# A change to a kernel

A Trainium2 kernel in Tile. Each change is traced through the code before it is run; then its result is given, and at the end why.

## The inputs

From the reference program:

~~~python
D_MODEL = 1024
BATCH = 1
SEQ = 256
DEPTH = 2
EPS = 1e-6
HG_HEADS = 4
HG_HEAD_DIM = 128
HG_DIM = HG_HEADS * HG_HEAD_DIM
GLA_HEADS = 4
GLA_DK = 64
GLA_DV = 128
GLA_KDIM = GLA_HEADS * GLA_DK
GLA_VDIM = GLA_HEADS * GLA_DV
GLA_RANK = 16
GLA_TAU = 16.0
LA_CHUNK = 64
NSA_HEADS = 8
NSA_KV_GROUPS = 2
NSA_REP = NSA_HEADS // NSA_KV_GROUPS
NSA_DH = 64
NSA_DIM = NSA_HEADS * NSA_DH
NSA_KV_DIM = NSA_KV_GROUPS * NSA_DH
CMP_STRIDE = 16
CMP_BLK = 2 * CMP_STRIDE
CMP_HID = 128
SLC_BLK = 64
N_SEL = 16
WIN = 512
Q_BLOCK = 128
ROPE_THETA = 500000.0
ROT_DIM = NSA_DH // 4
N_BRANCH = 3
FF_DIM = ((8 * D_MODEL // 3 + 255) // 256) * 256
IN_SPLITS = (HG_DIM, HG_DIM, HG_DIM, HG_DIM,
             GLA_KDIM, GLA_KDIM, GLA_VDIM, GLA_RANK, GLA_VDIM,
             NSA_DIM, NSA_KV_DIM, NSA_KV_DIM, NSA_KV_DIM, NSA_KV_DIM, NSA_KV_DIM, NSA_KV_DIM,
             3 * NSA_HEADS,
             N_BRANCH * D_MODEL)
IN_COLS = sum(IN_SPLITS)
CHUNK = 64
N_ODD = DEPTH // 2
def setup_inputs(seed=0):
    out = dict(first_inputs(seed))
    for name, value in second_inputs(seed + 1).items():
        if name != "x":
            out[name + "_2"] = value
    return out
def setup_inputs(seed=0):
    import zlib
    import numpy as np
    out = dict(_drawn_inputs(seed))
    spreads = {}
    factors = {'hg_lb': 2.908,
     'hg_norm_g': 4.204,
     'gla_norm_g': 3.474,
     'cmp_pos_k': 22.271,
     'pool_scale_2': 3.583,
     'rel_bias_2': 4.864,
     'ssm_conv_b_2': 5.849,
     'ssm_D_2': 3.702,
     'ssm_norm_w_2': 3.419,
     'moe_b_group_2': 17.644,
     'moe_b_expert_2': 22.626,
     'cmp_pos_v': 2.886,
     'norm2_g': 3.132}
    for name, (base, spread) in spreads.items():
        noise = np.random.default_rng([zlib.crc32(name.encode()), seed]).standard_normal(out[name].shape)
        drawn = base * np.exp(spread * noise) if base else spread * noise
        out[name] = __import__('jax').numpy.asarray(drawn.astype(out[name].dtype))
    for name, factor in factors.items():
        out[name] = (out[name] * factor).astype(out[name].dtype)
    return out
~~~

## The kernel

This version passes the check below. Parts that the changes do not touch are left out, as marked.

~~~python
from contextlib import ExitStack
import numpy as np
import concourse.bass as bass
import concourse.tile as tile
from concourse import mybir
from concourse._compat import with_exitstack
F32 = mybir.dt.float32
F32R = mybir.dt.float32r
BF16 = mybir.dt.bfloat16
U8 = mybir.dt.uint8
RATE, ARATE = 1.0, 0.7
AHK = 2
LATE = (("hf0", "hf1", "small"), ("hf0", "hf1"), ("q0",), (("dt",), ("b", 0)))
# ... lines 14 to 16 left out
OP = mybir.AluOpType
AX = mybir.AxisListType
PSUM = bass.MemoryType.PSUM
D = 1024
T = 256
KC = 8
FF = 2816
NEG = -1.0e30
# ... lines 25 to 33 stand in the diff
    o, d = 0, {}
    for n, w in items:
        d[n] = (o, w)
        o += w
    return d, o
_COFF, _CW = _offsets(_CONST)
_CR = _COFF["masks"][0]
def _constants():
    c = np.zeros((128, _CW), np.float32)
    def put(n, a):
        o, w = _COFF[n]
# ... lines 45 to 51 stand in the diff
    u, t = i[:, None], i[None, :]
    expo, masks = [], []
    for h in (64, 32, 16, 8, 4, 2, 1):
        mid = (t // (2 * h)) * 2 * h + h
# ... lines 56 to 62 left out
    put("expo", np.stack(expo, 1).astype(np.float32))
    put("masks", np.stack(masks, 1).astype(np.float32))
# ... lines 65 to 71 left out
    put("rope", rot.T)
    inv = np.float32(500000.0) ** (-np.arange(0, 16, 2, dtype=np.float32) / np.float32(16))
    ang = np.arange(256, dtype=np.float32)[None, :] * inv.astype(np.float32)[:, None]
    cos = np.ones((128, 256), np.float32)
# ... lines 76 to 80 left out
    put("cos", cos)
    put("sin", sin)
    put("causal", np.where(i[None, :] <= i[:, None], 0.0, NEG))
    put("chunk", np.where(i[None, :] // 64 <= (127 - i[:, None]) // 64, 0.0, NEG))
    n = np.arange(15)
    tt = np.arange(2)[None, :, None] * 128 + i[:, None, None]
    put("cmp_mask", np.where(n[None, None, :] * 16 + 31 <= tt, 0.0, NEG).astype(np.float32))
    put("cmp_ok", (tt[:, :, 0] >= 31).astype(np.float32))
    pool = np.zeros((128, 4, 384), np.float32)
    for g, w in enumerate((2, 4, 8, 16)):
        full = np.zeros((256, 256), np.float32)
        for tq in range(256):
            lo = max(0, tq - w + 1)
            full[lo:tq + 1, tq] = np.float32(1.0) / np.float32(min(tq + 1, w))
            full[tq, tq] -= 1.0
        pool[:, g, 0:256] = full[0:128]
        pool[:, g, 256:384] = full[128:256, 128:256]
    put("pool", pool)
# ... lines 99 to 104 stand in the diff
_VEC = [
    ("norm1_g", 16), ("norm2_g", 16), ("hg_lb", 8), ("hg_norm_g", 8), ("gla_norm_g", 8), ("final_norm_g", 8),
    ("c_2", 8), ("ada_b_2", 96), ("norm1_w_2", 16), ("norm2_w_2", 16), ("pool_scale_2", 4),
    ("ssm_conv_w_2", 128), ("ssm_conv_b_2", 32), ("ssm_norm_w_2", 16), ("final_norm_w_2", 8), ("ssm_D_2", 16),
# ... lines 109 to 113 left out
def _pack(inputs):
    v = np.zeros((128, _VW), np.float32)
    def put(n, a):
        o, w = _VOFF[n]
        v[:, o:o + w] = a
    for n, _ in _VEC:
        if n == "ssm_D_2":
            a = np.repeat(np.asarray(inputs[n]).reshape(-1), 64)
        elif n in ("pos_k", "pos_v"):
            a = np.asarray(inputs["cmp_" + n])
            put(n, a.reshape(2, 16, 128).transpose(2, 0, 1).reshape(128, 32))
            continue
        elif n == "moe_shift_b":
            a = np.asarray(inputs["ada_b_2"]).reshape(2, 6, 128, 8)[:, 3]
            put(n, a.transpose(1, 0, 2).reshape(128, 16))
# ... lines 129 to 131 left out
        put(n, a.reshape(-1, 128).T)
    mb = np.concatenate([np.asarray(inputs["moe_b_group_2"]).reshape(2, 4),
                         np.asarray(inputs["moe_b_expert_2"]).reshape(2, 32)], 1)
    row = np.concatenate([np.asarray(inputs["ssm_dt_bias_2"]).reshape(-1),
                          np.asarray(inputs["ssm_A_log_2"]).reshape(-1), mb.reshape(-1)])[None]
# ... lines 137 to 142 left out
def kernel_body(ctx: ExitStack, tc: tile.TileContext, A, out, parts=None, taps=None):
# ... lines 144 to 146 left out
    const = ctx.enter_context(tc.tile_pool(name="const", bufs=1))
    res = ctx.enter_context(tc.tile_pool(name="res", bufs=1))
    wr = ctx.enter_context(tc.tile_pool(name="wr", bufs=5))
    ws = ctx.enter_context(tc.tile_pool(name="ws", bufs=4))
    t4 = ctx.enter_context(tc.tile_pool(name="t4", bufs=20))
    t2 = ctx.enter_context(tc.tile_pool(name="t2", bufs=8))
    t1 = ctx.enter_context(tc.tile_pool(name="t1", bufs=10))
# ... lines 154 to 158 left out
    def T4(dt=F32, name="t4"):
        return t4.tile([128, 1024], dt, tag="t4", name=name)
    def T2(dt=F32, name="t2"):
        return t2.tile([128, 512], dt, tag="t2", name=name)
    def T1(dt=F32, name="t1"):
        return t1.tile([128, 256], dt, tag="t1", name=name)
    def PM():
        return pm.tile([128, 512], F32, tag="pm", name="pm")
    def PA():
        return pa.tile([128, 512], F32, tag="pa", name="pa")
    V, S, G, P = nc.vector, nc.scalar, nc.gpsimd, nc.tensor
    lut, turns = {"set": None}, {}
    SETS = {AF.Exp: (6, 0), AF.Ln: (6,), AF.Tanh: (0, 18), AF.Silu: (18,)}
# ... lines 172 to 184 left out
    def act(o, i, func, **kw):
        sets = SETS.get(func)
        if sets is None:
            return S.activation(o, i, func, **kw)
        if lut["set"] not in sets:
            use_tables(sets[0])
        t = turn_of()
        ins = S.activation(o, i, func, **kw)
        if t[0]:
            behind(ins.ins, [t[0]])
        t[1].append(ins.ins)
        return ins
    cst = const.tile([128, _CR], F32, name="cst")
    vec = const.tile([128, _VW], F32, name="vec")
    row = const.tile([128, _RW], F32, name="row")
    def C(n):
        o, w = _COFF[n]
        return cst[:, o:o + w]
    def C2(n, w):
        o, _ = _COFF[n]
        return cst[:, o:o + w]
    def VC(n, j=0, w=None):
        o, ww = _VOFF[n]
        return vec[:, o + j:o + (ww if w is None else j + w)]
# ... lines 209 to 215 stand in the diff
    for c in range(2):
        nc.sync.dma_start(xt[c], xin[:, c, :])
    use_tables(6)
    nc.scalar.dma_start(vec, A["vec"])
    nc.gpsimd.dma_start(row, A["row"].to_broadcast([128, _RW]))
    plan = []
    at = {"load": 0, "split": 0, "take": 0}
    live, raws = {}, {}
    def split(src, hi, lo):
        act(hi, src, AF.Copy)
        V.tensor_tensor(lo, src, hi.bitcast(F32), op=OP.subtract)
# ... lines 227 to 236 left out
    def emit_split(i):
        key, kc, n, _ = plan[i]
# ... lines 239 to 243 left out
        for k0 in range(0, kc, step):
            m = min(step, kc - k0)
            hi, lo = (ws.tile([128, 1024], F32R, tag=nm, name=nm)[:, 0:m * n].rearrange("p (k n) -> p k n", k=m) for nm in ("whi", "wlo"))
            split(r[:, k0:k0 + m, :], hi, lo)
            pieces.append((k0, m, hi, lo))
# ... lines 249 to 430 left out
    def mm3(ps, lh, rh, n, start=True, stop=True):
        total = 3 * n
        i = 0
        for a, b in ((0, 0), (0, 1), (1, 0)):
            for k in range(n):
                P.matmul(ps, lh(k)[a], rh(k)[b], start=(start and i == 0), stop=(stop and i == total - 1),
                         skip_group_check=True)
# ... lines 438 to 441 left out
        for q, (k0, m, hi, lo) in enumerate(w):
# ... lines 443 to 453 left out
    def prod_early(jobs, w, x, cost=0.0):
        first = True
        for p in range(2):
            for k0, m, *parts in w:
                for k in range(m):
                    for o, f in jobs:
                        lhsT, rhs = f(parts[p][:, k, :], x(k0 + k)[0])
                        P.matmul(o, lhsT, rhs, start=first, stop=False, skip_group_check=True)
                        first = False
        for q, (k0, m, hi, lo) in enumerate(w):
            for o, f in jobs:
                for k in range(m):
                    lhsT, rhs = f(hi[:, k, :], x(k0 + k)[1])
                    P.matmul(o, lhsT, rhs, start=False, stop=(q == len(w) - 1 and k == m - 1), skip_group_check=True)
            if cost:
                tick(cost * m)
    def cm_jobs(ps, n=2):
        return [(ps[:, i * 256:i * 256 + 256], lambda w, x, i=i: (w[:, i * 128:i * 128 + 128], x)) for i in range(n)]
    def cm2(w, h, early=False):
        ps = PM()
        (prod_early if early else prod)(cm_jobs(ps), w, h, cost=0.33)
        return ps
    def cm_small(w, h, n):
        ps = PM()
# ... lines 478 to 480 left out
        ps = PM()
        prod([(ps[:, t * 256:t * 256 + 256], lambda w, x, t=t: (x[:, t * 128:t * 128 + 128], w)) for t in range(2)], w, h, cost=0.33)
        return ps
    def rstd_tok(ps, n, scale):
        r, v, t = (t1.tile([128, 8], F32, tag="rtok", name=nm, bufs=8)[:, 0:n] for nm in ("rtok", "rv", "rt"))
        act(r, ps, AF.Ln, bias=eps[:, 0:1], scale=scale)
        act(r, r, AF.Exp, scale=-0.5)
        V.tensor_scalar(v, ps, scale, EPS, op0=OP.mult, op1=OP.add)
        newton(r, v, t)
        return r
    def newton(r, v, t):
        V.tensor_tensor(t, v, r, op=OP.mult)
        V.scalar_tensor_tensor(t, t, -0.5, r, op0=OP.mult, op1=OP.mult)
        V.scalar_tensor_tensor(r, t, 1.5, r, op0=OP.add, op1=OP.mult)
    def spread(r, n):
        ps = PA()
# ... lines 497 to 505 stand in the diff
            self.ps, self.g, self.sq = None, g, []
            use_tables(6)
        def add(self, j):
            sq = T2(name="sq")
            act(sq, flat(x[:, 2 * j:2 * j + 2, :]), AF.Square)
            self.sq += [(0, 2 * j + i, sq[:, i * 256:i * 256 + 256]) for i in range(2)]
            if self.g is not None:
                sq = T2(name="sq")
                for i in range(2):
                    act(sq[:, i * 256:i * 256 + 256], x[:, 2 * j + i, :], AF.Square, scale=self.g[:, 2 * j + i:2 * j + i + 1])
                    self.sq.append((256, 2 * j + i, sq[:, i * 256:i * 256 + 256]))
        def sums(self):
            if self.ps is None:
                self.ps = PA()
            for c, k, sq in self.sq:
                q = k % 4 * 32
                P.matmul(self.ps[q:q + 32, c:c + 256], ones[:, 0:32], sq, start=(k < 4 and c == 0), stop=(k >= 4), skip_group_check=True)
            self.sq = []
        def finish(self):
            self.sums()
            n = 256 if self.g is None else 512
            s = T2(name="nsum")[:, 0:n]
            act(s, self.ps[:, 0:n], AF.Copy)
            self.ps = PA()
            for i in range(n // 128):
                P.matmul(self.ps[:, i:i + 1], s[:, i * 128:i * 128 + 128], C("quads"))
        def tok(self):
            self.finish()
            return rstd_tok(self.ps[:, 0:2], 2, 1.0 / D)
        def all(self):
            return spread(self.tok(), 2)
        def twice(self):
            self.finish()
            r, v, t = (t1.tile([128, 8], F32, tag="rtok", name=nm, bufs=8)[:, 0:4] for nm in ("rtok", "rv", "rt"))
            V.tensor_scalar(v[:, 0:2], self.ps[:, 0:2], 1.0 / D, EPS, op0=OP.mult, op1=OP.add)
            V.tensor_scalar(t[:, 0:2], v[:, 0:2], EPS, None, op0=OP.mult)
            V.scalar_tensor_tensor(v[:, 2:4], self.ps[:, 2:4], 1.0 / D, t[:, 0:2], op0=OP.mult, op1=OP.add)
            act(r, v, AF.Ln)
# ... lines 544 to 546 left out
    class Gained:
        def __init__(self, g):
            self.g, self.hs = g, [[v3(T4(F32R, name="h_hl")) for _ in range(2)] for _ in range(2)]
        def add(self, j):
            for k in (2 * j, 2 * j + 1):
                hi, lo = self(k)
# ... lines 553 to 556 left out
    def norm_h(r, gcol, shift=None, mid=None):
        hs = [[v3(T4(F32R, name="h_hl")) for _ in range(2)] for _ in range(2)]
        hf = [T1(name="h") for _ in range(KC)]
        for k, h in enumerate(hf):
            hi = hs[k // 4][0][:, k % 4, :]
# ... lines 562 to 568 left out
        for k, h in enumerate(hf):
            hi, lo = hs[k // 4][0][:, k % 4, :], hs[k // 4][1][:, k % 4, :]
# ... lines 571 to 575 left out
    def gates_silu(dst_ap, ps_ap, n):
        th = T2(name="th")[:, 0:n]
        act(th, ps_ap, AF.Tanh, scale=0.5)
        V.scalar_tensor_tensor(dst_ap, th, 1.0, ps_ap, op0=OP.add, op1=OP.mult)
    def flat(ap):
        return ap.rearrange("p a t -> p (a t)")
    def v3(tl, n=4):
        return tl.rearrange("p (a t) -> p a t", a=n)
# ... lines 584 to 588 left out
    eps = const.tile([128, 1], F32, name="eps")
    V.memset(eps, EPS)
    ssq = t1.tile([128, 8], F32, tag="rtok", name="ssq", bufs=8)[:, 0:2]
    for c in range(2):
        act(T4(name="xsq"), xt[c], AF.Square, accum_out=ssq[:, c:c + 1])
    r_in = rstd_tok(ssq, 2, 1.0 / D)
    h_in = Gained(VC("norm1_g", 0, 8)) if "a0" in parts else None
    for k in range(0, KC, 2):
        ps = PA()
        for kk in range(2):
            for c in range(2):
                P.transpose(ps[:, kk * 256 + c * 128:kk * 256 + c * 128 + 128], xt[c][:, (k + kk) * 128:(k + kk) * 128 + 128], ident)
        if k < 4:
            V.tensor_copy(flat(x[:, k:k + 2, :]), ps)
        else:
            act(flat(x[:, k:k + 2, :]), ps, AF.Copy)
# ... lines 605 to 608 left out
    tmpc = [T4(name="tmpc") for _ in range(3)]
    mo, eo = _COFF["masks"][0], _COFF["expo"][0]
    nc.gpsimd.dma_start(tmpc[0][:, 0:704], A["consts"][:, mo:mo + 704])
    nc.gpsimd.dma_start(tmpc[1], A["consts"][:, eo:eo + 1024])
    nc.gpsimd.dma_start(tmpc[2][:, 0:128], A["consts"][:, eo + 1024:eo + 1152])
    masks_u = const.tile([128, 448], U8, name="masks_u")
    G.tensor_copy(masks_u, tmpc[0][:, 0:448])
# ... lines 616 to 621 stand in the diff
    ident_b = const.tile([128, 128], BF16, name="ident_b")
    G.tensor_copy(ident_b, ident)
    count_b = const.tile([128, 2, 128], BF16, name="count_b")
    G.tensor_copy(count_b[:, 0, :], C("tris"))
    G.memset(count_b[:, 1, :], 1.0)
    causal_b = const.tile([128, 128], BF16, name="causal_b")
    G.tensor_copy(causal_b, tmpc[0][:, 448:576])
    chunk_b = const.tile([128, 128], BF16, name="chunk_b")
    G.tensor_copy(chunk_b, tmpc[0][:, 576:704])
    cact = const.tile([128, 8], F32, name="cact")
    mods = {l: res.tile([128, 48], F32, name=f"mod{l}") for l in range(2) if f"b{l}" in parts}
    moe_shift = {l: res.tile([128, 8], F32, name=f"mshift{l}") for l in mods}
    def ada_start():
        cc = VC("c_2")
        act(cact, cc, AF.Tanh, scale=0.5)
        V.scalar_tensor_tensor(cact, cact, 1.0, cc, op0=OP.add, op1=OP.mult)
        V.tensor_scalar(cact, cact, 0.5, None, op0=OP.mult)
    accs = []
    def ada_v(l, g, r):
        acc = T1(name="aacc")
        V.tensor_scalar(acc, r[:, 0, :], cact[:, 0:1], None, op0=OP.mult)
        for k in range(1, KC):
            V.scalar_tensor_tensor(acc, r[:, k, :], cact[:, k:k + 1], acc, op0=OP.mult, op1=OP.add)
            if k % 2:
                yield 0.7
        accs.append((l, g, acc))
        if g % 4 == 3 or g == 23:
            some = list(accs)
            accs.clear()
            ps = PA()
            for q, (_, _, acc) in enumerate(some):
                P.matmul(ps[q * 32:q * 32 + 32, 0:256], ones[:, 0:32], acc, start=True, stop=True, skip_group_check=True)
            n = len(some)
            sm = T1(name="asum")
            act(sm[0:n * 32, :], ps[0:n * 32, 0:256], AF.Copy)
# ... lines 657 to 665 stand in the diff
                V.tensor_tensor(cut.rearrange("p (q k) -> p q k", k=8), sm.rearrange("p (q k) -> p q k", k=8), C("fold").unsqueeze(2).to_broadcast([128, 32, 8]), op=OP.mult)
                V.tensor_reduce(m, cut.rearrange("p (q k) -> p k q", k=8), axis=AX.X, op=OP.add)
                V.tensor_tensor(m, m, VC("moe_shift_b", l * 8, 8), op=OP.add)
            yield 0.3
    def shifted(out, keys, shift, name, vector=False):
        for key in keys:
            r = raws[key]
            w = r.shape[2]
            m = min(w, 128)
            if vector:
                acc = T1(name="sacc")[:, 0:w]
# ... lines 677 to 680 left out
            for i in range(w // m):
                if vector:
                    P.matmul(ps[0:m, i:i + 1], acc[:, i * m:i * m + m], ones[:, 0:1])
                for k in range(0 if vector else KC):
                    P.matmul(ps[0:m, i:i + 1], r[:, k, i * m:i * m + m], shift[:, k:k + 1], start=(k == 0), stop=(k == KC - 1), skip_group_check=True)
            out[key] = res.tile([128, 2], F32, name=f"{name}{len(out)}")
            V.tensor_copy(out[key][0:m, 0:w // m], ps[0:m, 0:w // m])
    def late(ps, r, bias):
        t, o = T2(name="late"), T2(name="lateb")
        V.tensor_tensor(v3(t, 2), v3(ps, 2), r.unsqueeze(1).to_broadcast([128, 2, 256]), op=OP.mult)
        for i in range(2):
            act(o[:, i * 256:i * 256 + 256], t[:, i * 256:i * 256 + 256], AF.Identity, bias=bias[:, i:i + 1])
# ... lines 693 to 695 left out
        V.scalar_tensor_tensor(g, mod[:, off:off + 8], 1.0, VC(wname, l * 8, 8), op0=OP.add, op1=OP.mult)
        return g
    def gated_attention(cs, hpc, q, k, lg_hi, lg_lo, v, ob):
        dk = 128 // hpc
# ... lines 700 to 705 stand in the diff
            return [a[:, :, j * 128:j * 128 + 128] for j in range(4)] + [b[:, :, j * 128:j * 128 + 128] for j in range(3)]
        for c in cs:
            ex = [T4(name="ex") for _ in range(2)]
            for half in range(2):
                for tt in range(2):
                    ps = PA()
                    o = half * (512 + tt * 128)
                    for i, lg in enumerate((lg_hi, lg_lo)):
                        P.matmul(ps, lg[:, tt, c * 128:c * 128 + 128], expo_r[:, o:o + 512], start=(i == 0), stop=(i == 1))
                    act(ex[half][:, tt * 512:tt * 512 + 512], ps, AF.Exp)
# ... lines 716 to 735 stand in the diff
                    P.matmul(ps[:, ts], k[pr, c, ts], q[pr, c, ts])
                P.matmul(ps[:, 256:384], suf[pr], pre[pr])
# ... lines 738 to 757 stand in the diff
                act(ob[:, H, :], po[:, 0:256], AF.Copy)
                yield 0.6
    def head_norm(lanes, gname, l, ob):
        for g in lanes:
            yield from g
        ps = PA()
        for i in range(2):
# ... lines 765 to 776 stand in the diff
            yield 0.8
    def zipped(*gens):
        gens = list(gens)
        while gens:
            for g in list(gens):
                try:
                    yield next(g)
                except StopIteration:
                    gens.remove(g)
    def softmax_rows(ps_ap, p_ap, scale_ap):
        st = t1.tile([128, 4], F32, tag="st", name="st", bufs=12)
        V.tensor_reduce(st[:, 0:1], ps_ap, axis=AX.X, op=OP.max, negate=True)
        act(p_ap, ps_ap, AF.Exp, bias=st[:, 0:1], accum_out=st[:, 1:2])
# ... lines 790 to 793 left out
    lbv = const.tile([128, 4, 5], F32, name="lbv")
    dl = lbv[:, :, 0]
    def lower_bounds():
        lb0, lb1 = VC("hg_lb", 0, 4), VC("hg_lb", 4, 4)
        tc.keep_in_program_order(V.tensor_tensor(dl, lb1, lb0, op=OP.subtract))
        act(lbv[:, :, 1], dl, AF.Abs)
        act(lbv[:, :, 1], lbv[:, :, 1], AF.Exp, scale=-1.0)
        act(lbv[:, :, 1], lbv[:, :, 1], AF.Ln, bias=1.0)
        V.scalar_tensor_tensor(lbv[:, :, 2], dl, 0.0, lbv[:, :, 1], op0=OP.min, op1=OP.subtract)
        V.tensor_tensor(lbv[:, :, 3], lbv[:, :, 2], dl, op=OP.subtract)
        act(lbv[:, :, 4], lbv[:, :, 3], AF.Exp)
        V.tensor_scalar(lbv[:, :, 4], lbv[:, :, 4], 0.5, None, op0=OP.mult)
    LOGLB, HALF1MLB = lbv[:, :, 2], lbv[:, :, 4]
    def rope(ps_ap, dst, n, sc):
        raw = T2(name="rraw")[:, 0:n * 256]
        act(raw, ps_ap, AF.Copy, scale=sc)
        pr = PA()
        for i in range(n):
            P.matmul(pr[:, i * 256:i * 256 + 256], C("rope"), raw[:, i * 256:i * 256 + 256])
        tmp = v3(T2(name="rtmp")[:, 0:n * 256], n)
        V.tensor_tensor(tmp, v3(pr[:, 0:n * 256], n), C("sin").unsqueeze(1).to_broadcast([128, n, 256]), op=OP.mult)
        d3 = v3(dst, n)
        V.tensor_tensor(d3, v3(raw, n), C("cos").unsqueeze(1).to_broadcast([128, n, 256]), op=OP.mult)
        V.tensor_tensor(d3, d3, tmp, op=OP.add)
    def compress(src, pos, w1, w2, name, ret):
# ... lines 819 to 824 left out
        for gg in range(2):
            pr = slice(gg * 64, gg * 64 + 64)
# ... lines 827 to 836 left out
        ps = PA()
# ... lines 838 to 849 left out
        V.tensor_tensor(t, u, u, op=OP.mult)
        V.tensor_scalar(t, t, 0.044715, 1.0, op0=OP.mult, op1=OP.add)
        V.tensor_tensor(t, t, u, op=OP.mult)
        act(t, t, AF.Tanh, scale=0.7978845608028654)
        V.tensor_scalar(t, t, 1.0, 0.5, op0=OP.add, op1=OP.mult)
        V.tensor_tensor(u, t, u, op=OP.mult)
        yield 1.0
        ps3 = PA()
        if name == "k":
            kc = t1.tile([128, 32], F32, tag="kc", name="kc", bufs=1)
            G.memset(kc, 0.0)
            for gg in range(2):
                pr = slice(gg * 64, gg * 64 + 64)
# ... lines 863 to 873 left out
    def nsa(l, qn, nkc, nvc, kv, gt, yn):
# ... lines 875 to 881 left out
        for tt in range(2):
# ... lines 883 to 908 left out
        def cmp_out(r, pcs):
            pos[r] = PM()
            rs = slice(r * 32, r * 32 + 32)
# ... lines 912 to 914 left out
        def scores(r, b):
            pss, ps_ = [PA() for _ in range(2)], []
            for tt in range(2):
                o, n = tt * 128, 128 * (tt + 1)
                for gg in range(2):
                    pr = slice(gg * 64, gg * 64 + 64)
# ... lines 921 to 932 left out
        def turn(ps_):
            ts_ = []
            for p in ps_:
                pt = PA()
                for i in range(3):
                    P.transpose(pt[:, i * 128:i * 128 + 128], p[:, i * 128:i * 128 + 128], ident)
                pts = T2(name="pts")[:, 0:384]
# ... lines 940 to 973 left out
    def block_a(l, r, hx):
# ... lines 975 to 1006 left out
        act(spa, spa, AF.Exp, scale=-1.0)
        act(spa, spa, AF.Ln, bias=1.0)
        V.scalar_tensor_tensor(lfa, hfa, 0.0, spa, op0=OP.min, op1=OP.subtract)
        V.scalar_tensor_tensor(spa, hfa, 0.0, spa, op0=OP.max, op1=OP.add)
        kh = v3(T4(name="kh"))
        act(flat(kh), spa, AF.Exp, scale=-1.0)
# ... lines 1013 to 1031 left out
        for tt in range(2):
# ... lines 1033 to 1036 left out
        ps = PA()
        for tt in range(2):
# ... lines 1039 to 1041 left out
        act(lae, lae, AF.Exp, scale=-1.0)
        act(lae, lae, AF.Ln, bias=1.0)
        V.scalar_tensor_tensor(la, ps, 0.0, lae, op0=OP.min, op1=OP.subtract)
# ... lines 1045 to 1049 left out
        ps = PA()
        for tt in range(2):
# ... lines 1052 to 1064 left out
        for nm, dst, sc in (("gq", qg, 0.125), ("gk", kg, 1.0)):
# ... lines 1066 to 1078 left out
        ps = cm2(W("nc"), h)
# ... lines 1080 to 1082 left out
        for nm, kd, vd in (("ns", nks, vs), ("nw", nkw, vw)):
# ... lines 1084 to 1088 left out
            pt = PA()
# ... lines 1090 to 1112 left out
        for y, on, sg in ((yh, on_h, sgh), (yg, on_g, sgo)):
# ... lines 1114 to 1165 left out
        hx, bias = None, {}
# ... lines 1167 to 1194 left out
    class Tokens:
        def __init__(self, l, mod):
# ... lines 1197 to 1204 left out
            for k in range(KC):
                P.matmul(ps[:, 0:36], shift[:, k:k + 1].to_broadcast([128, 128]), w[:, k, :], start=(k == 0), stop=(k == KC - 1))
            self.bias = t1.tile([128, 36], F32, tag="rbias", name="rbias", bufs=1)
            V.tensor_tensor(self.bias, ps[:, 0:36], ROW("moe_b")[:, l * 36:l * 36 + 36], op=OP.add)
            self.lg, self.xt = None, []
        def turned(self, j):
# ... lines 1211 to 1215 left out
            self.xt.append(T2(name="xt"))
            for tt in range(2):
                d = slice(tt * 256, tt * 256 + 256)
                act(self.xt[j][:, d].rearrange("p (b i a) -> p i b a", b=8, i=2), ps[:, d].rearrange("p (i b a) -> p i b a", i=2, b=8), AF.Copy)
        def logits(self, j):
            if self.lg is None:
                self.lg = PA()
            for k in (2 * j, 2 * j + 1):
                for tt in range(2):
                    P.matmul(self.lg[:, tt * 36:tt * 36 + 36], x[:, k, tt * 128:tt * 128 + 128], self.w[:, k, :], start=(k + tt == 0), stop=(k == KC - 1), skip_group_check=True)
    def out_proj(name, kc, rhs, gate, toks):
# ... lines 1227 to 1239 left out
                V.scalar_tensor_tensor(xs, ps[:, i * 256:i * 256 + 256], gate[:, 2 * g + i:2 * g + i + 1], xs, op0=OP.mult, op1=OP.add)
            nrm.add(g)
        ahead()
        toks.turned(3)
# ... lines 1244 to 1249 stand in the diff
            if i < 4:
                st1[i] = []
                pss = [PA() for _ in range(2)]
                for tt in range(2):
                    o, n = tt * 128, 128 * (tt + 1)
                    for j in range(2):
                        pr = slice(j * 64, j * 64 + 64)
                        P.matmul(pss[j][:, o:o + n], q[pr, i, tt * 128:tt * 128 + 128], k[pr, i, 0:n], start=(tt == 0), stop=False, skip_group_check=True)
                for j in range(2):
                    for tt in range(2):
                        P.matmul(pss[j][:, tt * 256:tt * 256 + 128], ident_b, chunk_b, start=False, stop=True, skip_group_check=True)
                for j in range(2):
                    hd = 2 * i + j
                    p = T2(name="pp")[:, 0:384]
                    for tt in range(2):
                        o, n = tt * 128, 128 * (tt + 1)
                        bias = bias0[:, hd, :] if tt == 0 else bias1[hd // 4][:, hd % 4, :]
                        V.tensor_tensor(p[:, o:o + n], pss[j][:, o:o + n], bias, op=OP.add)
                        softmax_rows(p[:, o:o + n], p[:, o:o + n], None)
                    st1[i].append(p)
                yield 2.0
            if 1 <= i <= 4:
                st2[i - 1] = []
# ... lines 1273 to 1284 stand in the diff
                c = i - 2
                pts = st2.pop(c)
                po = PA()
                for s in range(2):
                    for j in range(2):
                        pr = slice(j * 64, j * 64 + 64)
                        hs = slice((2 * c + j) * 64, (2 * c + j) * 64 + 64)
                        P.matmul(po[pr, s * 128:256], v[:, s, hs], pts[j][:, s * 256:s * 256 + 256 - s * 128], start=(s == 0), stop=(s == 1), skip_group_check=True)
                split(po[:, 0:256], mi[0][1][:, c, :], mi[1][1][:, c, :])
                yield 1.2
    def mix_layer(l, mod, r, after, hx, bias):
        pws = [T4(name="poolc")[:, 0:768].rearrange("p (g t) -> p g t", g=2) for _ in range(2)]
# ... lines 1297 to 1299 left out
        pool_w = T2(name="pool_w").rearrange("p (g d) -> p g d", g=4)
# ... lines 1301 to 1303 left out
        nc.gpsimd.dma_start(bias0, bass.AP(tensor=rel.tensor, offset=129, ap=[[1, 128], [513, 8], [1, 128]]))
        bias1 = [T4(name="bias1").rearrange("p (h s) -> p h s", h=4) for _ in range(2)]
        for i in range(2):
            nc.gpsimd.dma_start(bias1[i], bass.AP(tensor=rel.tensor, offset=1 + i * 4 * 513, ap=[[1, 128], [513, 4], [1, 256]]))
        lates = {}
        if hx:
            r1 = T1(name="r1")
            act(r1, r, AF.Copy)
# ... lines 1312 to 1317 left out
        q, k = v3(T4(name="q")), v3(T4(name="k"))
        u, v = (T4(name=nm).rearrange("p (a t) -> p a t", a=2) for nm in ("u", "v"))
        for g in range(2):
            n = f"q{g}"
            if n in lates:
                ps = late(lates[n], r, bias["mix", n])
            else:
# ... lines 1325 to 1332 stand in the diff
            act(flat(k[:, 2 * g:2 * g + 2, :]), ps, AF.Copy)
        for g in range(2):
            ps = tm2(take("mix", f"v{g}"), h)
            ada_at("mix", f"v{g}")
            act(v[:, :, g * 256:g * 256 + 256], ps.rearrange("p (a t) -> p a t", a=2), AF.Copy)
        mi = [[v3(T4(F32R, name="mi")) for _ in range(2)] for _ in range(2)]
        sides.append(chunk_attention(q, k, v, bias0, bias1, mi))
        weave["rate"] = 2.0
        for g in range(2):
            ps = tm2(take("mix", f"u{g}"), h)
            ada_at("mix", f"u{g}")
            act(u[:, :, g * 256:g * 256 + 256], ps.rearrange("p (a t) -> p a t", a=2), AF.Copy)
        pls = []
        for g in range(4):
            ps = PA()
            P.matmul(ps[:, 0:256], u[:, 0, g * 128:g * 128 + 128], pws[g // 2][:, g % 2, 0:256], start=True, stop=False, skip_group_check=True)
            P.matmul(ps[:, 128:256], u[:, 1, g * 128:g * 128 + 128], pws[g // 2][:, g % 2, 256:384], start=False, stop=True, skip_group_check=True)
            pl = T1(name="pl")
            act(pl, ps[:, 0:256], AF.Copy)
            pls.append(pl)
            tick(0.7)
        for g in range(4):
            ps2 = PA()
            P.matmul(ps2[:, 0:256], pool_w[:, g, :], pls[g])
            po = T1(name="plo")
            V.tensor_scalar(po, ps2[:, 0:256], VC("pool_scale_2", g, 1), None, op0=OP.mult)
            split(po, mi[0][0][:, g, :], mi[1][0][:, g, :])
# ... lines 1360 to 1365 left out
    def ssm_heads(gp, ahl, cb, xs, xd):
        for ch in range(4):
            gi = ch // 2
            cbg = cb[:, gi * 384:gi * 384 + 384]
# ... lines 1370 to 1394 left out
            for s in range(2):
                for j in range(2):
                    pr = slice(j * 64, j * 64 + 64)
# ... lines 1398 to 1406 left out
    def ssm_layer(l, mod, r, hx, bias):
# ... lines 1408 to 1423 left out
        def conv(key, tile0, dst, tanh):
            ps = late(lates[key], r, bias[key]) if key in lates else cm2(take(*key), h, early=(key == ("ssm", "c", 0)))
            pv = ps.rearrange("p (a t) -> p a t", a=2)
# ... lines 1427 to 1440 left out
        ps = PA()
        for tt in range(2):
# ... lines 1443 to 1449 left out
        act(de, de, AF.Exp, scale=-1.0)
        act(na, ROW("ssm_A_log_2"), AF.Exp)
        act(de, de, AF.Ln, bias=1.0)
        V.scalar_tensor_tensor(dt, dt, 0.0, de, op0=OP.max, op1=OP.add)
        V.scalar_tensor_tensor(a, dt, -1.0, na.unsqueeze(1).to_broadcast([128, 2, 32]), op0=OP.mult, op1=OP.mult)
        split(a, ahl[:, 0], ahl[:, 1])
        V.tensor_scalar(dt, dt, 0.5, None, op0=OP.mult)
        cb = []
        for g in range(8):
# ... lines 1459 to 1464 left out
            V.tensor_tensor(d[:, 0:256], ps[:, 0:256], C2("tri", 256), op=OP.mult)
            V.tensor_tensor(d[:, 256:384], ps[:, 256:384], C("tri"), op=OP.mult)
# ... lines 1467 to 1469 left out
        for gp in range(4):
            t = v3(T4(name="xs"))
# ... lines 1472 to 1475 left out
            for tt in range(2):
                ps = PA()
                for c in range(4):
                    P.transpose(ps[:, c * 128:c * 128 + 128], t[:, c, tt * 128:tt * 128 + 128], ident)
                V.tensor_tensor(d[:, tt, :].rearrange("p (h d) -> p h d", h=8), ps.rearrange("p (h d) -> p h d", h=8),
                                dt[:, tt, gp * 8:gp * 8 + 8].unsqueeze(2).to_broadcast([128, 8, 64]), op=OP.mult)
# ... lines 1482 to 1485 left out
        y = [[None] * 4 for _ in range(2)]
        def finish(gp, sz):
            V.scalar_tensor_tensor(flat(sz), flat(xs[gp]), 0.5, flat(sz), op0=OP.mult, op1=OP.mult)
            yield 1.1
            ps = PA()
            for gi in range(2):
# ... lines 1492 to 1502 stand in the diff
            for c in range(4):
                V.scalar_tensor_tensor(sz[:, c, :], sz[:, c, :], VC("ssm_norm_w_2", gp * 4 + c, 1), rs[:, c // 2 * 256:c // 2 * 256 + 256], op0=OP.mult, op1=OP.mult)
            split(flat(sz), flat(y[0][gp]), flat(y[1][gp]))
            yield 2.0
        for gp in range(4):
            sz = v3(T4(name="sz"))
# ... lines 1509 to 1515 left out
    def moe_layer(l, mod, r, toks):
        def R(n, name, dt=F32):
            return t1.tile([128, 2, n], dt, tag=f"r{n}" if dt == F32 else f"b{n}", name=name, bufs=8 if n <= 8 and dt == F32 else 1)
        def b3(ap, n):
            return ap.to_broadcast([128, 2, n])
        lg = R(36, "lg36")
        for tt in range(2):
            V.scalar_tensor_tensor(lg[:, tt, :], toks.lg[:, tt * 36:tt * 36 + 36], r[:, tt:tt + 1], toks.bias, op0=OP.mult, op1=OP.add)
        ht = [[T4(F32R, name="ht") for _ in range(2)] for _ in range(2)]
# ... lines 1525 to 1529 left out
        for j, tt in pieces:
            act(hv(0, j, tt), xv(j, tt), AF.Copy, scale=r[:, tt:tt + 1])
        def first_max(vals, n, desc, dt=F32):
# ... lines 1533 to 1535 left out
            V.tensor_tensor(eq, eq, desc.unsqueeze(1).to_broadcast([128, 2, n]), op=OP.mult)
# ... lines 1537 to 1541 left out
        ps = PA()
# ... lines 1543 to 1550 left out
                V.tensor_tensor(sel[:, tt], C("iota").unsqueeze(1).to_broadcast([128, 4, 128]),
                                slot[:, tt, :].unsqueeze(2).to_broadcast([128, 4, 128]), op=OP.is_equal)
        sel = T4(F32R, name="sel").rearrange("p (a g s) -> p a g s", a=2, g=4)
        select(sel)
        for j, tt in pieces:
# ... lines 1556 to 1558 left out
        V.tensor_tensor(ge, gl, b3(gm, 4), op=OP.subtract)
        act(ge, ge, AF.Exp)
        V.tensor_reduce(gs, ge, axis=AX.X, op=OP.add)
# ... lines 1562 to 1569 left out
        V.scalar_tensor_tensor(es2, oh1, NEG, es, op0=OP.mult, op1=OP.add)
        m2, oh2 = first_max(es2, 8, C("desc8"))
        p2, w1 = R(1, "p2"), R(1, "w1")
        V.tensor_tensor(p2, m2, m1, op=OP.subtract)
        act(p2, p2, AF.Exp)
        V.tensor_scalar(w1, p2, 1.0, None, op0=OP.add)
        V.reciprocal(w1, w1)
        V.tensor_tensor(w1, w1, gval, op=OP.mult)
        V.tensor_tensor(p2, p2, w1, op=OP.mult)
        V.tensor_tensor(oh1, oh1, b3(w1, 8), op=OP.mult)
        V.tensor_tensor(oh2, oh2, b3(p2, 8), op=OP.mult)
        V.tensor_tensor(oh1, oh1, oh2, op=OP.add)
        comb = t1.tile([128, 2, 4, 8], F32, tag="comb", name="comb", bufs=1)
        V.tensor_tensor(comb, oh1.unsqueeze(2).to_broadcast([128, 2, 4, 8]), ohk.unsqueeze(3).to_broadcast([128, 2, 4, 8]), op=OP.mult)
# ... lines 1584 to 1603 left out
        def turn_back(sel):
            selT = T4(F32R, name="selT").rearrange("p (g t) -> p g t", g=4)
            for g0 in range(0, 4, 2):
                pt = PA()
# ... lines 1608 to 1618 left out
        def turned(hd):
            pt = PA()
# ... lines 1621 to 1640 left out
        side, yps, w2s, gates, hds = {}, {}, {}, {}, {}
        later, bias = [], {}
# ... lines 1643 to 1676 left out
        ps = PA()
        for tt in range(2):
# ... lines 1679 to 1684 left out
        def overflow():
            with tc.If(most > 128):
# ... lines 1687 to 1691 left out
                for g in range(4):
# ... lines 1693 to 1702 left out
                    for e in range(8):
                        E = g * 8 + e
                        ps = PM()
                        for k0 in range(0, KC, 4):
# ... lines 1707 to 1709 left out
                            hl = [T4(F32R, name="ohl").rearrange("p (k n) -> p k n", k=4) for _ in range(2)]
# ... lines 1711 to 1716 left out
                        hl = [T4(F32R, name="ohl") for _ in range(2)]
# ... lines 1718 to 1755 left out
    r, h, bias = spread(r_in, 2), h_in, None
    for l in range(2):
        if f"a{l}" in parts:
            nrm, h, bias = block_a(l, r, h)
# ... lines 1760 to 1768 left out
    after = lambda: None
# ... lines 1770 to 1778 left out
    for l in range(2):
        if f"b{l}" in parts:
# ... lines 1781 to 1784 left out
            r, h, bias = moe_layer(l, mod, r, toks)
# ... lines 1786 to 1811 left out
_OUTS = [((1, 256, 1024), "float32")]
# ... lines 1813 to 1817 left out
def kernel(**inputs):
# ... lines 1819 to 1825 left out
    shape, dtype = _OUTS[0]
# ... lines 1827 to 1831 left out
~~~

## The check

Each version is built for the chip and then run in the instruction-level simulator with its race detector on. The run must end, and the outputs must be finite and agree with the reference within bounds. A version can fail by a data race, a semaphore race, a deadlock, NaN or inf, wrong values, a read of memory that it has not written, or a refusal by the build. The simulator fills memory that was never written with NaN and refuses most reads of bytes that still belong to an earlier tile. Tile gives a tile its slot at its first write; tiles of one tag take their slots in the order in which the code first writes them, while other ready work may be reordered; a deadlock over slots is found when the kernel is built.

## Change 1, to the kernel above

~~~diff
--- before.py
+++ after.py
@@ -25,9 +25,9 @@
 OFF = 4096.0
 EPS = 1e-6
 _CONST = [
-    ("ident", 128), ("tri", 128), ("ones", 128), ("flip", 128), ("tris", 128),
+    ("ident", 128), ("tri", 128), ("ones", 128), ("tris", 128),
     ("rope", 128), ("cos", 256), ("sin", 256), ("cmp_mask", 30), ("cmp_ok", 2),
-    ("iota", 128), ("quads", 1), ("fold", 32), ("desc4", 4), ("desc8", 8),
+    ("iota", 128), ("quads", 1), ("fold", 32), ("half", 2), ("desc4", 4), ("desc8", 8),
     ("masks", 7 * 64), ("causal", 128), ("chunk", 128), ("expo", 9 * 128), ("pool", 4 * 384),
 ]
 def _offsets(items):
@@ -45,7 +45,6 @@
         c[: a.shape[0], o:o + w] = a.reshape(a.shape[0], w)
     i = np.arange(128)
     put("ident", np.eye(128))
-    put("flip", np.eye(128)[::-1])
     put("ones", np.ones((128, 128)))
     put("tri", (i[:, None] <= i[None, :]))
     put("tris", (i[:, None] < i[None, :]))
@@ -99,6 +98,7 @@
     put("iota", np.broadcast_to(OFF + i[None, :], (128, 128)).astype(np.float32))
     put("quads", (i % 32 == 0)[:, None])
     put("fold", i[:, None] % 32 == np.arange(32)[None, :])
+    put("half", i[:, None] // 64 == np.arange(2)[None, :])
     put("desc4", np.broadcast_to(4.0 - np.arange(4)[None, :], (128, 4)).astype(np.float32))
     put("desc8", np.broadcast_to(8.0 - np.arange(8)[None, :], (128, 8)).astype(np.float32))
     return c
@@ -209,7 +209,7 @@
     def ROW(n):
         o, w = _ROFF[n]
         return row[:, o:o + w]
-    ident, flip, ones = C("ident"), C("flip"), C("ones")
+    ident, ones = C("ident"), C("ones")
     xin = A["x"].rearrange("b (c p) d -> p (b c) d", p=128)
     xt = [T4(name="xt") for _ in range(2)]
     nc.scalar.dma_start(cst[:, 0:384], A["consts"][:, 0:384])
@@ -497,9 +497,27 @@
         for i in range(n):
             P.matmul(ps[:, i * 128:i * 128 + 128], r[:, i:i + 1].to_broadcast([128, 128]), ident)
         return ps[:, 0:n * 128]
-    def tok_sums(ps, c, sq, start, stop):
-        for tt in range(2):
-            P.matmul(ps[:, c + tt:c + tt + 1], sq[:, tt * 128:tt * 128 + 128], ones[:, 0:1], start=start and tt == 0, stop=stop, skip_group_check=True)
+    def row_sums(ps, q, sq, start=True, stop=True):
+        P.matmul(ps[q * 32:q * 32 + 32, 0:256], ones[:, 0:32], sq, start=start, stop=stop, skip_group_check=True)
+    def rstd_rows(ps, n, scale):
+        m = n * 32
+        hl = T2(F32R, name="rhl")
+        hi, lo = hl[0:m, 0:256], hl[0:m, 256:512]
+        w, r = T2(name="rw"), T1(name="rr")[0:m, :]
+        v, t = w[0:m, 0:256], w[0:m, 256:512]
+        act(r, ps[0:m, 0:256], AF.Ln, bias=eps[0:m, 0:1], scale=scale)
+        act(r, r, AF.Exp, scale=-0.5)
+        V.tensor_scalar(v, ps[0:m, 0:256], scale, EPS, op0=OP.mult, op1=OP.add)
+        newton(r, v, t)
+        split(r, hi, lo)
+        return hi, lo
+    def spread_rows(hl, q0, n=2):
+        ps = PA()
+        m = hl[0].shape[0]
+        for i in range(n):
+            for s in range(2):
+                P.matmul(ps[:, i * 256:i * 256 + 256], picks_r[0:m, q0 + i:q0 + i + 1].to_broadcast([m, 128]), hl[s], start=(s == 0), stop=(s == 1))
+        return ps
     x = res.tile([128, KC, T], F32, name="x")
     class Norm:
         def __init__(self, g=None):
@@ -616,6 +634,8 @@
     expo_r = const.tile([128, 9 * 128], F32R, name="expo_r")
     G.tensor_copy(expo_r[:, 0:1024], tmpc[1])
     G.tensor_copy(expo_r[:, 1024:1152], tmpc[2][:, 0:128])
+    picks_r = const.tile([128, 4], F32R, name="picks_r")
+    G.tensor_copy(picks_r, ident[:, 0:128:32])
     ones_r = const.tile([128, 128], F32R, name="ones_r")
     G.tensor_copy(ones_r, ones)
     tri_r, diag_r = expo_r[:, 1024:1152], expo_r[:, 512:640]
@@ -657,9 +677,9 @@
             yield 0.5
             pt = PA()
             for i in range(2):
-                P.matmul(pt[:, i * 4:i * 4 + n], sm[0:n * 32, i * 128:i * 128 + 128], ident[0:n * 32, 0:n * 32:32])
+                P.transpose(pt[:, i * 128:i * 128 + n * 32], sm[0:n * 32, i * 128:i * 128 + 128], ident[0:n * 32, 0:n * 32])
             c = 2 * some[0][1]
-            V.tensor_tensor(mods[l][:, c:c + 2 * n].rearrange("p (q i) -> p i q", i=2), pt[:, 0:8].rearrange("p (i q) -> p i q", i=2)[:, :, 0:n],
+            V.tensor_tensor(mods[l][:, c:c + 2 * n].rearrange("p (q i) -> p i q", i=2), pt[:, 0:256].rearrange("p (i q r) -> p i q r", i=2, r=32)[:, :, 0:n, 0],
                             VC("ada_b_2", l * 48 + c, 2 * n).rearrange("p (q i) -> p i q", i=2), op=OP.add)
             if c == 24:
                 cut, m = T1(name="acut"), moe_shift[l]
@@ -700,6 +720,8 @@
         HS = (64, 32, 16, 8, 4, 2, 1)
         def side(ap, h, s):
             return ap.rearrange("p a (b r i) -> p a b r i", r=2, i=h)[:, :, :, s, :]
+        def tiles(sc):
+            return sc.rearrange("p (a t) -> p a t", a=2)[:, :, 0:128]
         def levels(ex):
             a = ex[0].rearrange("p (a t) -> p a t", a=2)
             b = ex[1][:, 128:896].rearrange("p (a t) -> p a t", a=2)
@@ -716,20 +738,31 @@
                 yield 1.2
             lv = levels(ex)
             k2, q2 = (a[:, c, :].rearrange("p (a t) -> p a t", a=2) for a in (k, q))
+            if hpc == 2:
+                qm = [T1(name="qm") for _ in range(2)]
+                for j in range(2):
+                    V.tensor_scalar(qm[j], q[:, c, :], C("half")[:, j:j + 1], None, op0=OP.mult)
+                bd = [T4(name="bd").rearrange("p (l a e t) -> p l a e t", l=4, a=2, e=2) for _ in range(2)]
             for j, h in enumerate(HS):
-                for s, o in ((0, k2), (1, q2)):
-                    e = side(lv[j], h, s)
-                    V.tensor_tensor(e, e, side(o, h, s), op=OP.mult)
+                e = side(lv[j], h, 0)
+                V.tensor_tensor(e, e, side(k2, h, 0), op=OP.mult)
+                e = side(lv[j], h, 1)
+                if hpc == 1:
+                    V.tensor_tensor(e, e, side(q2, h, 1), op=OP.mult)
+                else:
+                    for i in range(2):
+                        V.tensor_tensor(bd[j // 4][:, j % 4, :, i].rearrange("p a (b i) -> p a b i", i=h), e, side(qm[i].rearrange("p (a t) -> p a t", a=2), h, 1), op=OP.mult)
                 yield 0.4
             suf, pre = ex[1][:, 0:128], ex[1][:, 896:1024]
             V.tensor_tensor(suf, suf, k[:, c, 0:128], op=OP.mult)
             V.tensor_tensor(pre, pre, q[:, c, 128:256], op=OP.mult)
             yield 0.4
+            scs = []
             for j in range(hpc):
                 pr = slice(j * dk, j * dk + dk)
-                H = c * hpc + j
                 sc = T2(name="sc")
-                sc2 = sc.rearrange("p (a t) -> p a t", a=2)[:, :, 0:128]
+                scs.append(sc)
+                sc2 = tiles(sc)
                 ps = PA()
                 for tt in range(2):
                     ts = slice(tt * 128, tt * 128 + 128)
@@ -738,20 +771,30 @@
                 V.tensor_tensor(sc2, ps[:, 0:256].rearrange("p (a t) -> p a t", a=2), ident.unsqueeze(1).to_broadcast([128, 2, 128]), op=OP.mult)
                 act(sc[:, 128:256], ps[:, 256:384], AF.Copy)
                 yield 0.9
-                for l0, l1 in ((0, 4), (4, 7)):
-                    ps = PA()
-                    for l in range(l0, l1):
-                        for tt in range(2):
-                            o = (l - l0) * 128 + tt * 64
-                            m = 64 if l == 0 else 128
-                            P.matmul(ps[0:m, o:o + 64].rearrange("p (b i) -> p b i", i=HS[l]), lv[l][pr, tt, 0:m], side(lv[l], HS[l], 1)[pr, tt])
-                    if l0 == 0:
-                        act(sc2[0:64, :, 64:128], ps[0:64, 0:128].rearrange("p (a i) -> p a i", a=2), AF.Copy)
-                    for l in range(max(l0, 1), l1):
-                        h, o = HS[l], (l - l0) * 128
-                        V.copy_predicated(side(sc2, h, 1), masks_u[:, l * 64:l * 64 + 64].rearrange("p (b i) -> p b i", i=h).unsqueeze(1).to_broadcast([128, 2, 64 // h, h]),
-                                          ps[:, o:o + 128].rearrange("p (a b i) -> p a b i", a=2, i=h))
-                    yield 0.9
+            n = 4 // hpc
+            for l0 in range(0, 7, n):
+                ls = range(l0, min(l0 + n, 7))
+                ps = PA()
+                pv = ps.rearrange("p (l a e t) -> p l e a t", l=n, a=2, e=hpc)
+                for l in ls:
+                    m = 64 if l == 0 else 128
+                    for tt in range(2):
+                        o = ((l - l0) * 2 + tt) * 64 * hpc
+                        if hpc == 1:
+                            P.matmul(ps[0:m, o:o + 64].rearrange("p (b i) -> p b i", i=HS[l]), lv[l][:, tt, 0:m], side(lv[l], HS[l], 1)[:, tt])
+                        else:
+                            P.matmul(ps[0:m, o:o + 128], lv[l][:, tt, 0:m], bd[l // 4][:, l % 4, tt].rearrange("p e t -> p (e t)"))
+                for l in ls:
+                    h = HS[l]
+                    for j in range(hpc):
+                        if l == 0:
+                            act(tiles(scs[j])[0:64, :, 64:128], pv[0:64, 0, j], AF.Copy)
+                        else:
+                            V.copy_predicated(side(tiles(scs[j]), h, 1), masks_u[:, l * 64:l * 64 + 64].rearrange("p (b i) -> p b i", i=h).unsqueeze(1).to_broadcast([128, 2, 64 // h, h]),
+                                              pv[:, l - l0, j].rearrange("p a (b i) -> p a b i", i=h))
+                yield 0.9
+            for j, sc in enumerate(scs):
+                H = c * hpc + j
                 po = PA()
                 P.matmul(po[:, 0:256], v[:, 0, H * 128:H * 128 + 128], sc[:, 0:256], start=True, stop=False, skip_group_check=True)
                 P.matmul(po[:, 128:256], v[:, 1, H * 128:H * 128 + 128], sc[:, 256:384], start=False, stop=True, skip_group_check=True)
@@ -765,12 +808,12 @@
             sq = T2(name="osq")
             act(sq, flat(ob[:, 2 * i:2 * i + 2, :]), AF.Square)
             for j in range(2):
-                tok_sums(ps, (2 * i + j) * 2, sq[:, j * 256:j * 256 + 256], i + j == 0, True)
+                row_sums(ps, 2 * i + j, sq[:, j * 256:j * 256 + 256])
             yield 0.6
-        r = rstd_tok(ps[:, 0:8], 8, 1.0 / 128)
+        r = rstd_rows(ps, 4, 1.0 / 128)
         yield 1.0
         for i in range(2):
-            rs = spread(r[:, 4 * i:4 * i + 4], 4)
+            rs = spread_rows(r, 2 * i)
             yield 1.0
             for H in (2 * i, 2 * i + 1):
                 V.scalar_tensor_tensor(ob[:, H, :], ob[:, H, :], VC(gname, l * 4 + H, 1), rs[:, (H % 2) * 256:(H % 2) * 256 + 256], op0=OP.mult, op1=OP.mult)
@@ -1244,6 +1287,8 @@
         nrm.sums()
         toks.logits(3)
         return nrm.tok()
+    def backwards(ap, n):
+        return bass.AP(tensor=ap.tensor, offset=ap.offset + 127, ap=[list(ap.ap[0]), [128, n], [-1, 128]])
     def chunk_attention(q, k, v, bias0, bias1, mi):
         st1, st2 = {}, {}
         for i in range(6):
@@ -1273,12 +1318,12 @@
                 for j, p in enumerate(st1.pop(i - 1)):
                     pt = PA()
                     for b in range(3):
-                        P.matmul(pt[:, b * 128:b * 128 + 128], p[:, b * 128:b * 128 + 128], flip)
+                        P.transpose(pt[:, b * 128:b * 128 + 128], p[:, b * 128:b * 128 + 128], ident)
                     pts = T2(name="pts")[:, 0:384]
                     if j:
-                        act(pts, pt[:, 0:384], AF.Copy)
+                        act(backwards(pts, 3), v3(pt[:, 0:384], 3), AF.Copy)
                     else:
-                        V.tensor_copy(pts, pt[:, 0:384])
+                        V.tensor_copy(backwards(pts, 3), v3(pt[:, 0:384], 3))
                     st2[i - 1].append(pts)
                 yield 1.5
             if i >= 2:
@@ -1325,8 +1370,7 @@
                 ps = cm2(take("mix", n), h, early=True)
                 ada_at("mix", n)
             qd = flat(q[:, 2 * g:2 * g + 2, :])
-            qrev = bass.AP(tensor=qd.tensor, offset=qd.offset + 127, ap=[list(qd.ap[0]), [128, 4], [-1, 128]])
-            V.tensor_scalar(qrev, v3(ps), 0.125, None, op0=OP.mult)
+            V.tensor_scalar(backwards(qd, 4), v3(ps), 0.125, None, op0=OP.mult)
         for g in range(2):
             ps = cm2(take("mix", f"k{g}"), h)
             ada_at("mix", f"k{g}")
@@ -1492,11 +1536,11 @@
                 sq = T2(name="ssq")
                 act(sq, flat(sz[:, 2 * gi:2 * gi + 2, :]), AF.Square)
                 for c in range(2):
-                    tok_sums(ps, gi * 2, sq[:, c * 256:c * 256 + 256], gi + c == 0, c == 1)
+                    row_sums(ps, gi, sq[:, c * 256:c * 256 + 256], c == 0, c == 1)
             yield 1.5
-            r = rstd_tok(ps[:, 0:4], 4, 1.0 / 256)
+            r = rstd_rows(ps, 2, 1.0 / 256)
             yield 1.0
-            rs = spread(r, 4)
+            rs = spread_rows(r, 0)
             yield 1.0
             for s in range(2):
                 y[s][gp] = v3(T4(F32R, name="ys"))
~~~

### Trace

1. The diff, in order.
   - `_CONST`, `_constants`: `flip` (128 columns) goes and `half` (2) arrives before `masks`, so offsets move.
   - `ident, ones`: the name `flip` goes.
   - `tok_sums` gives way to `row_sums`, `rstd_rows`, `spread_rows` (tags t2 and t1, PSUM pa, `picks_r`).
   - `picks_r`: a new [128,4] F32R const tile.
   - `ada_v`: two matmuls become transposes into `pt`.
   - `gated_attention`: `tiles`, `qm` (2 T1), `bd` (2 T4), list `scs`, regrouped levels.
   - `head_norm` and ssm `finish`: callers of the row helpers.
   - `backwards`: used in `chunk_attention` for `pts` and in `mix_layer` for q.

2. Constants. Does `cst[:, 0:384]` still load ident, tri and ones? The list begins `("ident", 128), ("tri", 128), ("ones", 128)`, so yes. `half` precedes `masks`, so it lies below `_CR` and inside `cst`. `put("half", i[:, None] // 64 == np.arange(2)[None, :])` has shape (128,2): column 0 is one on rows 0..63, column 1 on rows 64..127. `mo` and `eo` come from `_COFF`, and masks+causal+chunk remain 448+128+128=704. The load of the later columns of `cst` is in left-out lines. `cst` shrinks by 126 columns (504 B per partition), and `picks_r` needs far less.

3. `row_sums` in `head_norm`. `ps[q*32:q*32+32, 0:256]` with `ones[:,0:32]` and `sq` [128,256] gives 32 equal rows of per-token sums. The calls use q = 2*i+j = 0,1,2,3, each `start=True`. Does the q=1 start damage q=0? The Trainium skill (PSUM) puts the cleared region at bank × written quadrant, and each call owns one quadrant and does not accumulate. In ssm, q=gi and c=0 starts, c=1 adds in the same quadrant and columns; the gi=1 start touches quadrant 1 only. Sums cover 256 channels, matching `1.0 / 256`.

4. `rstd_rows`. With n=4, m=128 and all four quadrants are written; with n=2, m=64 and rows 0..63 are written. `act(r, ps[0:m, 0:256], AF.Ln, bias=eps[0:m, 0:1], ...)` therefore reads only written rows. Ln and Exp both list table 6. `v` is written before `newton`, which writes `t` before reading it. `split(r, hi, lo)` fills both halves of `rhl`. All vector inputs start at partition 0. `hl` is created before `w` but written after it; slots go at first write, and no order is broken.

5. `spread_rows`. `picks_r` column q is `ident` column 32q, a one at row 32q. lhsT is that column broadcast to [m,128], rhs is `hl[s]` [m,256], both F32R on the same m partitions, so each output row is row 32q of hi, then of lo added (`start=(s == 0)`). For i=0 then i=1, the second start clears bits over the whole bank, but the first group has already finished both of its matmuls, and data are kept. For `head_norm`, q0=2i gives heads 2i and 2i+1 at columns 0 and 256, read as `(H % 2) * 256`. For ssm q0=0, rows 0 and 32 lie inside m=64, read as `c // 2 * 256`. A zero-step stationary operand already occurs in `spread` for F32; for F32R the Trainium skill states no special restriction, and the access pattern is otherwise a unit partition step, which is what the SBUF page requires. Two groups of 256 fp32 fill exactly one bank. `G.tensor_copy(picks_r, ident[:, 0:128:32])` writes all four columns as F32R from SBUF to SBUF, legal for GpSimd.

6. `ada_v`. `P.transpose(pt[:, i*128 : i*128+n*32], sm[0:n*32, ...], ident[0:n*32, 0:n*32])` gives [128, n*32]. Every 32-row group of `sm` is equal, so column 32q is the old value. The view `(i q r)` with i=2, r=32 has q=4 and `[:, :, 0:n, 0]` is [128,2,n], like the destination. For n<4 only written columns are read. fp32 transposes are not in the paired 2-byte case of the PSUM page. Closed.

7. `gated_attention`, hpc=2. `qm[j]` is q with the other head's 64 partitions zeroed. At j=0, h=64: `lv[0]` r=0 columns take k; r=1 columns times `qm[i]` go to `bd[0][:, 0, :, i]`. Middle, j=3, h=8: `bd[0][:, 3]`. Last, j=6, h=1: `bd[1][:, 2]`. `bd[1][:, 3]` is unwritten; is it read? Reads use l//4, l%4 for l ≤ 6, so it is not. bd holds 4·2·2·64=1024 floats, one T4.
   - Matmul: lhsT `lv[l][:, tt, 0:m]` over 128 partitions, rhs 128 columns (e t). Zeros in `qm` remove the other head, so column block e is head e's product.
   - The r=1 columns of lhsT now hold bare exponentials. Are those rows stored? For l=0, m=64 keeps only r=0 rows. For l≥1, `copy_predicated` through `masks_u` selects; rows outside the block pair were already meaningless in the old form. The lines that build the masks are left out, but the earlier full-column lhsT depended on the same selection.

8. Layout of `ps`. hpc=2: n=2, o=((l-l0)*2+tt)*128, matching `(l a e t)` with 256,128,64,1; last o=384, end 512. hpc=1: n=4, o=((l-l0)*2+tt)*64, last end 512. Groups are (0,1),(2,3),(4,5),(6) and (0..3),(4..6). `pv[0:64, 0, j]` is [64,2,64], equal to `tiles(scs[j])[0:64, :, 64:128]`. For l=6 in the hpc=2 case the written columns are 0..255 and `pv[:, 0, j]` lies there. Each matmul is its own group, so clearing bits loses nothing. The level overwrites follow the diagonal write of the same `sc`, in code order with Tile's dependencies. `po` reads 0:256 and 256:384, all written.

9. `backwards`. Old: `pt[s,t] = p[127-t, s]`. New: the transpose gives p[q,s] at column q, written to 127-q of each 128 block, the same values. Offset 127 with steps 128 and -1, counts 3 and 128, touches 0..383 of `pts`; first block 127..0, last 383..256. For q, count 4 reaches 511 in each half. The expression matches the former `qrev`, so the tile's bytes and partition step stand as before. Later reads are 0:256 and 256:384, covered. PSUM is only the source, on ACT or VectorE. Closed.

10. Slots. Could the extra live tiles close a cycle? The GLA lane now holds two `sc` (t2, 8 slots), two `qm` (t1, 10 slots) and two `ex` plus two `bd` (t4, 20 slots). `head_norm` adds `rw` and `rhl` in t2 and `rr` in t1 in place of rtok tiles; `rhl` lives across the spread yields, while `rw` and `rr` end at the split. `ada_v` may hold several `aacc` in t1. For these tiles, one GLA lane by itself needs 2 of 8, 2 of 10 and 4 of 20, and each is released by instructions that come without needing a further tile of the same tag beyond these. The interleaving in `block_a` and `nsa` and its other live tiles is left out, so the total cannot be formed. This remains open as a possible deadlock, not a shown one.

11. Names. Printed uses of `flip` and `tok_sums` are all replaced. `rstd_tok` and `spread` remain for `Norm` and `r_in`. `half` and `picks_r` are defined before the generators use them.

12. Weighing. No line yields wrong values, an unwritten read or an illegal operand. The riskiest new access is the full-partition matmul on `bd`, closed by the zeros of `qm` and by `m = 64 if l == 0 else 128` with the masks. The residual risk is slot pressure (D) in unseen interleaving, with a smaller one for the F32R broadcast operand. The forecast is a pass.

Verdict before the run: it passes the check (chance of passing: 72 in 100).

### Result

The version passed the check.

## Why change 1 passed

A near version failed with a data race:

~~~text
PsumBankConflict: PSUM bank conflict (core 0): PE WRITE(pa_1461) and the earlier PE WRITE(pa_1461) both use PSUM bank 5, partitions 0-31, and nothing orders them: the earlier instruction is PE instruction #836 and engine PE is only synchronized with PE instructions through #818. PSUM collision: two Tensor Engine matmuls from different row tiles (stationary operands at SBUF partitions 0 and 32, tiling mode 32x128) write the same PSUM bank quadrant (partitions 0-127 and 0-127) without ordering. The PE array runs different row tiles of one tiling mode concurrently; on trn2 this is NRT error 1004 (PSUM_COLLISION) at 4 or more fp32 columns per matmul and silently wrong sums at 1-2 columns.
[cut]
~~~

From that version to this one:

~~~diff
--- before.py
+++ after.py
@@ -514,8 +514,8 @@
     def spread_rows(hl, q0, n=2):
         ps = PA()
+        m = hl[0].shape[0]
         for i in range(n):
-            rs = slice((q0 + i) * 32, (q0 + i) * 32 + 32)
             for s in range(2):
-                P.matmul(ps[:, i * 256:i * 256 + 256], quads_r[rs, 0:1].to_broadcast([32, 128]), hl[s][rs, :], start=(s == 0), stop=(s == 1))
+                P.matmul(ps[:, i * 256:i * 256 + 256], picks_r[0:m, q0 + i:q0 + i + 1].to_broadcast([m, 128]), hl[s], start=(s == 0), stop=(s == 1))
         return ps
     x = res.tile([128, KC, T], F32, name="x")
@@ -635,6 +635,6 @@
     G.tensor_copy(expo_r[:, 0:1024], tmpc[1])
     G.tensor_copy(expo_r[:, 1024:1152], tmpc[2][:, 0:128])
-    quads_r = const.tile([128, 1], F32R, name="quads_r")
-    G.tensor_copy(quads_r, C("quads"))
+    picks_r = const.tile([128, 4], F32R, name="picks_r")
+    G.tensor_copy(picks_r, ident[:, 0:128:32])
     ones_r = const.tile([128, 128], F32R, name="ones_r")
     G.tensor_copy(ones_r, ones)
~~~

The easiest break was `spread_rows`, where two products go into one `ps`: `ps[:, i * 256:i * 256 + 256]` for i = 0 and 1, all 128 partitions of one bank.

The near version contracted over `rs`, 32 rows starting at `(q0 + i) * 32`. With q0 = 0 the stationary operands start at partitions 0 and 32, which are different row tiles. Its message fits exactly: stationary operands at SBUF partitions 0 and 32, tiling mode 32x128, both writes covering partitions 0-127 of one PA tile. It prints no source line, so likely the pair is the i = 0 and i = 1 products.

The deciding rule is in the message and in the Trainium skill's PSUM page: different row tiles may not write one bank quadrant at once. Disjoint columns do not help. That page also says matmul writes land in issue order, which the message does not accept between row tiles; the page's own row-tile measurement sides with the message.

Here `picks_r[0:m, q0 + i:q0 + i + 1]` and the whole `hl[s]` start at partition 0 for both i, with m = 128 or 64. Both products therefore use the same rows of the array, and the one-hot column picks row 32(q0 + i). `picks_r` supplies it from `ident[:, 0:128:32]`.

`row_sums` stays legal because its outputs differ in column tile while its operands span all 128 rows. The passing version on a chip: not run.

The trace in hindsight. Step 5 came closest: it places each product's two operands "on the same m partitions" and checks values and cleared bits, but never asks about row tiles. The pass was therefore forecast without closing the fault that the near version shows, and step 12 names the `bd` matmul as the riskiest access instead.

Step 10 is false in one detail: "`rw` and `rr` end at the split". `rw` holds `v` and `t`, last read inside `newton`, before `split(r, hi, lo)`; only `rr` lasts to the split.

The result settles step 10's open slot deadlock, and shows that the build and simulator accept the F32R broadcast operand of step 5. Step 2 (later `cst` load), step 7 (mask construction) and step 10 (interleaving) rested on left-out lines.

To carry over. When a change makes matmuls contract over partition slices, compare the start partitions and tiling modes of the stationary operands of all matmuls writing one PSUM bank quadrant: different row tiles of one tiling mode collide even at disjoint columns when nothing orders them, while a one-hot operand over the full row range keeps one row tile.
